# A change to a kernel

A Trainium2 kernel in raw Bass. Each change is traced through the code before it is run; then its result is given, and at the end why.

## The inputs

From the reference program:

~~~python
D_MODEL = 1024
BATCH = 1
SEQ = 2048
DEPTH = 1
DEC_BATCH = 8
DEC_SEQ = 8
PAST_LEN = 4096
PAGE_SIZE = 128
GLA_HEADS = 8
GLA_DK = 32
GLA_DV = 64
GLA_LOW_RANK = 16
GLA_GATE_NORM = 16.0
GLA_CHUNK = 64
SWA_HEADS = 8
SWA_KV_HEADS = 2
SWA_DIM = 64
WINDOW = 128
SWA_BLOCK = 128
MIX_WIDTH = GLA_HEADS * GLA_DV + SWA_HEADS * SWA_DIM
D_FF = -(-8 * D_MODEL // (3 * 256)) * 256
PLE_DIM = 256
EPS = 1e-6
IN_SPLITS = (GLA_HEADS * GLA_DK, GLA_HEADS * GLA_DK, GLA_HEADS * GLA_DV, GLA_HEADS * GLA_DV,
             GLA_LOW_RANK, SWA_HEADS * SWA_DIM, SWA_KV_HEADS * SWA_DIM, SWA_KV_HEADS * SWA_DIM)
D_IN = sum(IN_SPLITS)
kernel_name = "hymba_gla_swa_sink_alibi_decode_step"
_drawn_inputs = setup_inputs
def setup_inputs(seed: int = 0) -> dict:
    key = jax.random.key(seed)
    ks = jax.random.split(key, 24)
    f32 = jnp.float32
    def nrm(k, shape, scale):
        return jax.random.normal(k, shape, f32) * scale
    def gain(k, n):
        return 1.0 + 0.05 * jax.random.normal(k, (DEPTH, n), f32)
    w_buf = min(WINDOW, PAST_LEN)
    return {
        "x_prompt": nrm(ks[0], (BATCH, SEQ, D_MODEL), 1.0),
        "x_sample": nrm(ks[1], (DEC_BATCH, DEC_SEQ, D_MODEL), 1.0),
        "p_prompt": nrm(ks[2], (DEPTH, BATCH, SEQ, PLE_DIM), 1.0),
        "p_sample": nrm(ks[3], (DEPTH, DEC_BATCH, DEC_SEQ, PLE_DIM), 1.0),
        "state_gla": nrm(ks[4], (DEPTH, DEC_BATCH, GLA_HEADS, GLA_DK, GLA_DV), 0.5),
        "cache_swa_k": nrm(ks[5], (DEPTH, DEC_BATCH, w_buf, SWA_KV_HEADS, SWA_DIM), 1.0),
        "cache_swa_v": nrm(ks[6], (DEPTH, DEC_BATCH, w_buf, SWA_KV_HEADS, SWA_DIM), 1.0),
        "w_pre_mix": gain(ks[7], D_MODEL),
        "w_in": nrm(ks[8], (DEPTH, D_MODEL, D_IN), D_MODEL ** -0.5),
        "gla_gate_up": nrm(ks[9], (DEPTH, GLA_LOW_RANK, GLA_HEADS * GLA_DK), GLA_LOW_RANK ** -0.5),
        "gla_gate_b": nrm(ks[10], (DEPTH, GLA_HEADS * GLA_DK), 0.1),
        "gla_norm_w": gain(ks[11], GLA_DV),
        "swa_sinks": nrm(ks[12], (DEPTH, SWA_HEADS), 1.0),
        "w_out": nrm(ks[13], (DEPTH, MIX_WIDTH, D_MODEL), MIX_WIDTH ** -0.5),
        "w_post_mix": gain(ks[14], D_MODEL),
        "w_pre_ffn": gain(ks[15], D_MODEL),
        "w_gate": nrm(ks[16], (DEPTH, D_MODEL, D_FF), D_MODEL ** -0.5),
        "w_up": nrm(ks[17], (DEPTH, D_MODEL, D_FF), D_MODEL ** -0.5),
        "w_down": nrm(ks[18], (DEPTH, D_FF, D_MODEL), D_FF ** -0.5),
        "w_post_ffn": gain(ks[19], D_MODEL),
        "w_ple_gate": nrm(ks[20], (DEPTH, D_MODEL, D_MODEL), D_MODEL ** -0.5),
        "w_ple_proj": nrm(ks[21], (DEPTH, PLE_DIM, D_MODEL), PLE_DIM ** -0.5),
    }
def setup_inputs(seed=0):
    import zlib
    import numpy as np
    out = dict(_drawn_inputs(seed))
    spreads = {}
    factors = {'swa_sinks': 2.744}
    for name, (base, spread) in spreads.items():
        noise = np.random.default_rng([zlib.crc32(name.encode()), seed]).standard_normal(out[name].shape)
        drawn = base * np.exp(spread * noise) if base else spread * noise
        out[name] = __import__('jax').numpy.asarray(drawn.astype(out[name].dtype))
    for name, factor in factors.items():
        out[name] = (out[name] * factor).astype(out[name].dtype)
    return out
~~~

## The kernel

This version passes the check below. Parts that the changes do not touch are left out, as marked.

~~~python
from contextlib import ExitStack
import numpy as np
import concourse.bass as bass
from concourse import mybir
f32 = mybir.dt.float32
f32r = mybir.dt.float32r
u32 = mybir.dt.uint32
ACT = mybir.ActivationFunctionType
ALU = mybir.AluOpType
AX = mybir.AxisListType
P = 128
D_MODEL, SEQ, DEC_BATCH, DEC_SEQ, PLE_DIM, D_FF = 1024, 2048, 8, 8, 256, 2816
HEADS, DK, DV, LOW_RANK, KV_HEADS, SWA_DIM, WINDOW = 8, 32, 64, 16, 2, 64, 128
GATE_NORM, EPS = 16.0, 1e-6
CHUNKS = 4
LR_COLS, LR_SETS = 32, 4
PT = SEQ // CHUNKS
TILES = PT // P
NT = CHUNKS * TILES
DB = 2
NS = DEC_BATCH // DB
DT = DB * DEC_SEQ
# ... lines 23 to 28 left out
SCALE_G = DK ** -0.5
# ... lines 30 to 32 left out
LEVELS, DEC_LEVELS = 7, 3
SLOPES = [2.0 ** (-8.0 * (h + 1) / HEADS) for h in range(HEADS)]
ZQ, ZK, ZV, ZSQ, ZSK, ZSV, ZG, ZN = 0, 2, 4, 8, 12, 13, 14, 16
# ... lines 36 to 145 left out
SLOT, BEFORE, COUNT = [], [], []
# ... lines 147 to 200 left out
def tile_steps(kind, c, first, stride, tiles, gap=14):
    last = 0
    for i, t in enumerate(tiles):
        n = 16 if t < NT else 10
        off = gap * min(i, TILES) + 8 * max(0, i - TILES)
        for s in range(n):
            last = first + int((off + s) * stride)
            beside(kind, c, last, "tile", t, s)
    return last
# ... lines 210 to 298 left out
        self.sem, self.a, self.b = sem, a, b
    def at(self, t, k):
        return (t * self.a if t <= NT else NT * self.a + (t - NT) * self.b) + k
def level_index(t, l):
    return t * LEVELS + l if t < NT else NT * LEVELS + (t - NT) * DEC_LEVELS + l
def build(nc, A, O):
    ctx = ExitStack()
    with ctx:
        def sb(name, shape, dt=f32):
            return ctx.enter_context(nc.sbuf_tensor(name, shape, dt))
        def sem(name):
            return ctx.enter_context(nc.semaphore(name))
# ... lines 311 to 317 left out
        ident = sb("ident", [P, P])
        head_mask = sb("head_mask", [P, 4])
        pair_mask = sb("pair_mask", [P, 2])
        lev_mask = sb("lev_mask", [P, LEVELS, P // 2], u32)
# ... lines 322 to 331 left out
        S = sb("S", [P, 2, 4 * DV])
        Sd = sb("Sd", [P, DB, 2, 4 * DV])
        Sc = sb("Sc", [P, 2, DV])
        Sdc = sb("Sdc", [P, DB, 2, DV])
# ... lines 336 to 399 left out
        eg, ke, qe = r("eg", [P, 2, P]), r("ke", [P, 2, P]), r("qe", [P, 2, P])
# ... lines 401 to 406 left out
        sc = r("sc", [P, 2, 4, 2, P])
        pt = [sc[:, hf, :, :, :].rearrange("p m g k -> p (m g k)").rearrange("p (g n) -> p g n", g=2)
              for hf in range(2)]
        scd = put("R", sc_at, "scd", [P, P + DT])
        ptd = put("R", sc_at + 1024, "ptd", [P, 2 * P])
        ktok2 = put("R", sc_at + 4096, "ktok2", [P, DB, 2 * P])
# ... lines 413 to 420 left out
        ps = ctx.enter_context(nc.psum_tensor("ps", [P, 8, 512], f32))
# ... lines 422 to 429 left out
        def acc(g, c):
            return ps[:, 4 + 2 * (g % 2):6 + 2 * (g % 2), 0:HW] if wide(c) else ps[:, 5 + 2 * (g % 2), :]
        def banks(b, c, part=slice(0, P)):
            return ps[part, b:b + 2, 0:HW] if wide(c) else ps[part, b, :]
# ... lines 434 to 461 left out
        def spans(t):
            return [(0, slice(0, P))] if t < NT else \
                [(b, slice(DEC_SEQ * b, DEC_SEQ * b + DEC_SEQ)) for b in range(DB)]
        def split_blocks(ap, l):
            return ap.rearrange("p q (b two s) -> p q b two s", two=2, s=1 << l)
        def rows(g):
            return slice(DV * g, DV * g + DV)
        def score_bank(m, g):
            n = 2 * P * (m % 2)
            return ps[:, 4 + 2 * g, n:n + 2 * P].rearrange("p (h k) -> p h k", h=2)
        def head_mean(part, jj):
# ... lines 473 to 481 stand in the diff
        w_in = [sem(f"w_in{s}") for s in range(2)]
        w_hi, w_lod = sem("w_hi"), sem("w_lod")
        w_out = [sem(f"w_out{s}") for s in range(2)]
        w_parts = [sem(f"w_parts{s}") for s in range(3)]
        gd = sem("group_done")
        ev = [sem(f"evicted{s}") for s in range(2)]
        x_first = [sem(f"x_first{k}") for k in range(KM)]
        x_in = [sem(f"x_in{k}") for k in range(KM)]
        r_in = [sem(f"r_in{k}") for k in range(KM)]
        h_out = [sem(f"h_out{k}") for k in range(KM)]
        z_out = [sem(f"z_out{s}") for s in range(4)]
# ... lines 493 to 505 left out
        L, LD = LEVELS, DEC_LEVELS
        p_diff = Count(sem("p_diff"), 2 * L, 2 * LD)
# ... lines 508 to 516 left out
        v_lev = Count(sem("v_lev"), 3 * L, 3 * LD)
        v_put = Count(sem("v_put"), 2 * L, 2 * LD)
        v_den = Count(sem("v_den"), 2, 2)
        v_um = Count(sem("v_um"), 2, 2 * DB)
        a_q = Count(sem("a_q"), 0, 3)
        a_lev = Count(sem("a_lev"), L, LD)
        a_eg = Count(sem("a_eg"), 3, 1 + 2 * DB)
        a_vt = Count(sem("a_vt"), 1, 1)
        a_sv = Count(sem("a_sv"), 2, 2)
        a_kt = Count(sem("a_kt"), 1, 1)
        a_exp = Count(sem("a_exp"), HEADS + 1, 2)
        a_norm = Count(sem("a_norm"), HEADS, 1)
        a_pt = Count(sem("a_pt"), 4, 2)
# ... lines 530 to 532 left out
        t_lev = Count(sem("t_lev"), L, LD)
# ... lines 534 to 536 left out
        t_u = Count(sem("t_u"), 1, DB)
        t_pt = Count(sem("t_pt"), 2, 1)
# ... lines 539 to 577 left out
        loads = [(head_w[:], A["head_w"]), (ident[:], A["ident"]), (head_mask[:], A["head_mask"]),
# ... lines 579 to 584 left out
        def _(sp):
# ... lines 586 to 660 left out
            def load_state(s):
                sp.dma_start(vdec[:, :, :], A["cache_vr"][:, s * DB * P:(s + 1) * DB * P]
                             .rearrange("p (b n) -> p b n", b=DB)).then_inc(sv_in, 16)
                for hh in range(4):
                    r_ = slice(DK * hh, DK * hh + DK)
                    sp.dma_start(Sd[r_, :, :, DV * hh:DV * hh + DV].rearrange("p b q v -> p (b q) v"),
                                 A["state"][r_, s * DB * 2 * DV:(s + 1) * DB * 2 * DV]
                                 .rearrange("p (b v) -> p b v", v=DV)).then_inc(sv_in, 16)
                sp.dma_start(Sdc[:, :, :, :].rearrange("p b q v -> p (b q v)"),
                             A["state"][:, s * DB * 2 * DV:(s + 1) * DB * 2 * DV]).then_inc(sv_in, 16)
# ... lines 671 to 688 left out
            def tile(t, s):
# ... lines 690 to 699 left out
                if t == NT - 1:
# ... lines 701 to 703 left out
                    if s == 15:
                        sp.wait_ge(v_um.sem, v_um.at(t, 2))
                        sp.dma_start(O["state_p"], Sc[:, :, :]).then_inc(last_out, 16)
                if t >= NT:
# ... lines 708 to 711 left out
                    if s == 9:
                        sp.wait_ge(v_um.sem, v_um.at(t, 2 * DB))
                        sp.dma_start(O["state"][:, j * DB * 2 * DV:(j + 1) * DB * 2 * DV],
# ... lines 715 to 720 left out
            def step(what, *a):
# ... lines 722 to 731 left out
                elif what == "head" and a[2] == 0:
                    c, part, _ = a
                    if part == 0:
                        t = chunk_tiles(c)[-1]
                        sp.wait_ge(t_pv.sem, t_pv.at(t, 1))
                        sp.wait_ge(v_um.sem, v_um.at(t, 2 if t < NT else 2 * DB))
# ... lines 738 to 793 left out
        def _(gp):
# ... lines 795 to 828 left out
            def diagonal(t):
                w = tw(t)
                gp.wait_ge(a_sv.sem, a_sv.at(t, 1))
                if t_o.at(t, 0) > 0:
                    gp.wait_ge(t_o.sem, t_o.at(t, 0))
                TT(A_t[0:w, :, 0:w], ident[0:w, 0:w].rearrange("p (a i) -> p a i", a=1).broadcast_to([w, HEADS, w]),
                   lane(dsb[0:w, :], HEADS).broadcast_to([w, HEADS, w]), ALU.mult).then_inc(p_A.sem, 1)
            def queries(t):
# ... lines 837 to 840 left out
                TT(qe[:, :, 0:w], zs(t, ZQ, ZQ + 2), eg[:, :, 0:w], ALU.mult).then_inc(p_qe.sem, 1)
            def state(t):
                gp.wait_ge(t_o.sem, t_o.at(t, 1))
                gp.wait_ge(v_um.sem, v_um.at(t, 2))
                TT(S[:, :, :].rearrange("p q (h v) -> p q h v", h=4),
                   Sc[:, :, :].rearrange("p q (h v) -> p q h v", h=1).broadcast_to([P, 2, 4, DV]),
                   head_mask[:, :].rearrange("p (a h v) -> p a h v", a=1, v=1).broadcast_to([P, 2, 4, DV]), ALU.mult
# ... lines 848 to 888 left out
        def _(act):
# ... lines 890 to 896 left out
            def split(n):
# ... lines 898 to 903 left out
                A_(wh[s][:], w_raw[s][:], ACT.Copy).then_inc(w_hi, 1)
            def evict(n, i):
# ... lines 906 to 910 left out
                if u.kind == "z":
# ... lines 912 to 914 left out
                    A_(flat(zst[m % 4][:, 0:width(c)], c), acc(g, c), ACT.Copy, scale=scale).then_inc(ev[g % 2], 1)
                elif u.kind == "out":
                    A_(flat(mixO[:, m, 0:width(c)], c), acc(g, c), ACT.Copy).then_inc(ev[g % 2], 1)
# ... lines 918 to 922 left out
                elif u.kind == "dn":
                    if (16 * KM * c if not wide(c) else 0) > 0:
                        act.wait_ge(y_out, 16 * KM * c if not wide(c) else 0)
                    A_(flat(mF(c, m), c), acc(g, c), ACT.Copy).then_inc(ev[g % 2], 1)
                elif u.kind == "proj":
# ... lines 928 to 932 left out
                    A_(flat(dst, c), acc(g, c), ACT.Copy).then_inc(ev[g % 2], 1)
# ... lines 934 to 940 left out
            def late(c, f):
# ... lines 942 to 951 left out
                A_(dst[:, f % 4, :], tb[:, 0:width(c)], ACT.Copy, scale=0.5).then_inc(a_gh, 1)
# ... lines 953 to 986 left out
            def large(name, ks):
                kind, c = name[0], int(name[1])
                hi = split_at(name)[0]
                for k in ks:
# ... lines 991 to 999 left out
                    A_(hi[:, k, :], norm_src(name, k) if kind != "O" else mixO[:, k, 0:width(c)], ACT.Copy
# ... lines 1001 to 1007 left out
            def gate(c, s):
                n = width(c)
                if s == 1:
# ... lines 1011 to 1013 left out
                    A_(flat(ta[:, 0:n], c), banks(2 if wide(c) else 4, c), ACT.Copy
# ... lines 1015 to 1022 left out
            def head(c, part, s):
# ... lines 1024 to 1026 left out
                if s == 1:
                    if part == 0:
                        t = chunk_tiles(c)[-1]
                        act.wait_ge(t_pv.sem, t_pv.at(t, 1))
                        act.wait_ge(v_um.sem, v_um.at(t, 2 if t < NT else 2 * DB))
                        act.wait_ge(a_o.sem, a_o.at(t, 1))
                        act.wait_ge(v_put.sem, v_put.at(t, 2 * (L if t < NT else LD)))
# ... lines 1034 to 1052 left out
            def lev(t, l):
                i, w = level_index(t, l), tw(t)
                act.wait_ge(p_diff.sem, 2 * i + 2)
                A_(e_lev[i % 4][:, :, 0:w], e_lev[i % 4][:, :, 0:w], ACT.Exp, scale=1 / GATE_NORM
                   ).then_inc(a_lev.sem, 1)
            def ends(t):
                w = tw(t)
                act.wait_ge(p_gend.sem, p_gend.at(t, 1 if t < NT else DB))
                if v_um.at(t, 0) > 0:
                    act.wait_ge(v_um.sem, v_um.at(t, 0))
                if p_qe.at(t, 0) > 0:
                    act.wait_ge(p_qe.sem, p_qe.at(t, 0))
                A_(eg[:, :, 0:w], zs(t, ZG, ZG + 2), ACT.Exp, scale=1 / GATE_NORM).then_inc(a_eg.sem, 1)
# ... lines 1066 to 1071 left out
            def diagonal(t):
# ... lines 1073 to 1076 left out
                A_(dsb[0:w, :], ps[0:w, 3, P:P + HEADS], ACT.Copy).then_inc(a_sv.sem, 1)
                if t_pv.at(t, 0) > 0:
                    act.wait_ge(t_pv.sem, t_pv.at(t, 0))
                A_((vsp[t % 2] if t < NT else vdn)[0:w, :], ps[0:w, 3, 0:P], ACT.Copy).then_inc(a_sv.sem, 1)
            def values(t):
                w = tw(t)
                act.wait_ge(t_vt.sem, t_vt.at(t, 1))
                if t_o.at(t, 0) > 0:
                    act.wait_ge(t_o.sem, t_o.at(t, 0))
                A_(vtok[0:w, :], ps[0:w, 2, :], ACT.Copy).then_inc(a_vt.sem, 1)
            def by_token(t):
                w = tw(t)
                act.wait_ge(t_kt.sem, t_kt.at(t, 1))
# ... lines 1090 to 1096 stand in the diff
                    for g in range(2):
                        i = 2 * m + g
                        A_(sc[:, :, m, g, :], sc[:, :, m, g, :], ACT.Exp, bias=st[:, 3, i:i + 1],
                           accum_out=st[:, 5, i:i + 1]).then_inc(a_exp.sem, 1)
                if ms[-1] == 3:
                    A_(st[:, 6, :], st[:, 4, :], ACT.Exp).then_inc(a_exp.sem, 1)
            def normalise(t, ms):
                act.wait_ge(v_den.sem, v_den.at(t, 2))
                for m in ms:
                    for g in range(2):
                        i = 2 * m + g
                        A_(sc[:, :, m, g, :], sc[:, :, m, g, :], ACT.Copy, scale=st[:, 8, i:i + 1]
                           ).then_inc(a_norm.sem, 1)
# ... lines 1110 to 1116 stand in the diff
                A_(mixO[:, 0:4, tokens(t)], ps[:, 0, 0:4 * w].rearrange("p (j i) -> p j i", j=4), ACT.Copy
                   ).then_inc(a_o.sem, 1)
            def out_window(t):
                act.wait_ge(t_pv.sem, t_pv.at(t, 1))
                for b, r_ in spans(t):
                    n = 4 * (r_.stop - r_.start)
                    o = tokens(t).start
                    A_(mixO[:, 4:8, o + r_.start:o + r_.stop],
                       ps[:, 2, n * b:n * b + n].rearrange("p (m i) -> p m i", m=4), ACT.Copy).then_inc(a_pv.sem, 1)
            def prompt_tile(t, s):
                if s == 0:
                    lev(t, 0)
                    lev(t, 1)
                elif s == 2:
                    ends(t)
                    lev(t, 2)
                elif s == 3:
# ... lines 1134 to 1154 stand in the diff
            def sample_tile(t, s):
                j = t - NT
                if s == 0:
                    act.wait_ge(zt_in[0], zt_val(NT))
                    if t_sc.at(t, 0) > 0:
                        act.wait_ge(t_sc.sem, t_sc.at(t, 0))
                    A_(sqd[:, :].rearrange("p (b m i) -> p m b i", b=DB, m=4),
                       zs(t, ZSQ, ZSQ + 4).rearrange("p m (b i) -> p m b i", b=DB), ACT.Copy).then_inc(a_q.sem, 1)
                    act.wait_ge(kd_in, 32 * (j + 1))
                    for g in range(2):
                        A_(kdec[rows(g), :, g, P:P + DT],
                           zs(t, ZSK, ZSK + 1)[rows(g), :, :].broadcast_to([DV, DB, DT]), ACT.Copy
                           ).then_inc(a_q.sem, 1)
                    lev(t, 0)
                    lev(t, 1)
                elif s == 2:
                    diagonal(t)
                    ends(t)
                    lev(t, 2)
                elif s == 3:
                    values(t)
                    act.wait_ge(v_max.sem, v_max.at(t, 4))
                    A_(scd[:], scd[:], ACT.Exp, bias=st_dec[:, 1:2], accum_out=st_dec[:, 3:4]).then_inc(a_exp.sem, 1)
                    A_(st_dec[:, 4:5], st_dec[:, 2:3], ACT.Exp).then_inc(a_exp.sem, 1)
                elif s == 5:
                    by_token(t)
                    act.wait_ge(v_den.sem, v_den.at(t, 2))
                    A_(scd[:], scd[:], ACT.Copy, scale=st_dec[:, 7:8]).then_inc(a_norm.sem, 1)
                elif s == 7:
# ... lines 1184 to 1192 stand in the diff
                    squares(*a)
                elif what == "ln":
                    root(*a)
                elif what == "sp":
                    large(*a)
                elif what == "gate":
                    gate(*a)
                elif what == "head":
                    head(*a)
                elif what == "tile":
                    (prompt_tile if a[0] < NT else sample_tile)(*a)
                elif what == "psplit":
# ... lines 1205 to 1208 left out
                    A_(dst, src, ACT.Copy).then_inc(p_hi, 1)
# ... lines 1210 to 1228 left out
        def _(dve):
# ... lines 1230 to 1383 left out
            def decay(t, l):
                i, w = level_index(t, l), tw(t)
                s, n = 1 << l, tw(t) >> (l + 1)
                e = split_blocks(e_lev[i % 4][:, :, 0:w], l)
                dve.wait_ge(a_lev.sem, i + 1)
                if i >= 4:
                    dve.wait_ge(t_lev.sem, i - 3)
                V.tensor_tensor(kd[i % 4][:, :, 0:w], zs(t, ZK, ZK + 2), e_lev[i % 4][:, :, 0:w], ALU.mult
                                ).then_inc(v_lev.sem, 1)
                if l == 0:
                    dve.wait_ge(v_qm.sem, v_qm.at(t, 2))
                for q in range(2):
                    V.tensor_tensor(
                        qd[i % 4][:, q, :, 0:w // 2].rearrange("p h (b s) -> p h b s", s=s),
                        split_blocks(qm[:, q, :, 0:w], l)[:, :, :, 1, :],
                        e[:, q:q + 1, :, 1, :].broadcast_to([P, 2, n, s]), ALU.mult).then_inc(v_lev.sem, 1)
# ... lines 1400 to 1407 stand in the diff
                    dve.wait_ge(p_A.sem, p_A.at(t, 1))
                for r_ in range(2):
                    V.copy_predicated(
                        split_blocks(A_t[0:w, 4 * r_:4 * r_ + 4, 0:w], l)[:, :, :, 1, :],
                        lev_mask[0:w, l:l + 1, 0:w // 2].rearrange("p h (b s) -> p h b s", s=s)
                        .broadcast_to([w, 4, n, s]),
                        level_bank(r_, l, w).rearrange("p (h b s) -> p h b s", h=4, s=s)).then_inc(v_put.sem, 1)
            def scores(t, rnd):
                dve.wait_ge(t_sc.sem, t_sc.at(t, rnd + 1))
                if rnd == 0:
                    if t_pv.at(t, 0) > 0:
                        dve.wait_ge(t_pv.sem, t_pv.at(t, 0))
                for m in (2 * rnd, 2 * rnd + 1):
                    for g in range(2):
                        V.scalar_tensor_tensor(sc[:, :, m, g, :], dist[:, 0 if t else 1, :, :], -SLOPES[4 * g + m],
                                               score_bank(m, g), ALU.mult, ALU.add).then_inc(v_sc.sem, 1)
            def maxima(t):
                dve.wait_ge(v_sc.sem, v_sc.at(t, 8))
                V.tensor_reduce(st[:, 0, :], sc[:, :, :, :, :].rearrange("p h m g k -> p (m g) h k"), AX.XY, ALU.max
                                ).then_inc(v_max.sem, 1)
                dve.wait_ge(v_max.sem, v_max.at(t, 1))
                V.tensor_tensor(st[:, 2, :], st[:, 0, :], sinks[:], ALU.max).then_inc(v_max.sem, 1)
                dve.wait_ge(v_max.sem, v_max.at(t, 2))
                if a_exp.at(t, 0) > 0:
                    dve.wait_ge(a_exp.sem, a_exp.at(t, 0))
                V.tensor_scalar(st[:, 3, :], st[:, 2, :], -1.0, None, ALU.mult).then_inc(v_max.sem, 1)
                V.tensor_tensor(st[:, 4, :], sinks[:], st[:, 2, :], ALU.subtract).then_inc(v_max.sem, 1)
            def denominators(t):
                s_ = [st[:, i, :] for i in (5, 6, 7, 8)] if t < NT else [st_dec[:, i:i + 1] for i in (3, 4, 6, 7)]
                dve.wait_ge(a_exp.sem, a_exp.at(t, HEADS + 1 if t < NT else 2))
                V.tensor_tensor(s_[2], s_[0], s_[1], ALU.add).then_inc(v_den.sem, 1)
                dve.wait_ge(v_den.sem, v_den.at(t, 1))
                if a_norm.at(t, 0) > 0:
                    dve.wait_ge(a_norm.sem, a_norm.at(t, 0))
                V.reciprocal(s_[3], s_[2]).then_inc(v_den.sem, 1)
# ... lines 1443 to 1456 stand in the diff
                    masked_queries(t)
                elif s == 1:
                    scores(t, 0)
# ... lines 1460 to 1487 stand in the diff
                elif s == 1:
                    decay(t, 0)
                    decay(t, 1)
                elif s == 2:
                    dve.wait_ge(t_sc.sem, t_sc.at(t, 1))
                    if t_pv.at(t, 0) > 0:
                        dve.wait_ge(t_pv.sem, t_pv.at(t, 0))
                    if a_exp.at(t, 0) > 0:
                        dve.wait_ge(a_exp.sem, a_exp.at(t, 0))
                    V.tensor_tensor(scd[:], ps[:, 4, 0:P + DT], bias_dec[:], ALU.add).then_inc(v_sc.sem, 1)
                    dve.wait_ge(v_sc.sem, v_sc.at(t, 1))
                    V.reduce_max(st_dec[:, 0:1], scd[:], AX.X).then_inc(v_max.sem, 1)
                    dve.wait_ge(v_max.sem, v_max.at(t, 1))
                    V.tensor_tensor(st_dec[:, 5:6], st_dec[:, 0:1], sink_dec[:], ALU.max).then_inc(v_max.sem, 1)
                    dve.wait_ge(v_max.sem, v_max.at(t, 2))
                    V.tensor_scalar(st_dec[:, 1:2], st_dec[:, 5:6], -1.0, None, ALU.mult).then_inc(v_max.sem, 1)
                    V.tensor_tensor(st_dec[:, 2:3], sink_dec[:], st_dec[:, 5:6], ALU.subtract).then_inc(v_max.sem, 1)
                elif s == 3:
# ... lines 1506 to 1515 stand in the diff
                if what == "sq":
                    add_squares(*a)
                elif what == "newt":
                    newton(*a)
                elif what == "nm":
                    apply(*a)
                elif what == "sp":
                    small(*a)
                elif what == "gate":
                    gate(*a)
                elif what == "head":
# ... lines 1527 to 1564 left out
        def _(pe):
            MM, TR = nc.tensor.matmul, nc.tensor.transpose
# ... lines 1567 to 1574 left out
            def products(n, g, k, blk, kinds, first, last_):
                u = UNITS[n]
                xh, xl = operand(u)
                for x in kinds:
                    ww, xx = ((wh, xh), (wh, xl), (wl, xh))[x]
                    for hh, r_ in halves(u.c):
                        out = ps[:, 4 + 2 * (g % 2) + hh, 0:HW] if wide(u.c) else ps[:, 5 + 2 * (g % 2), :]
                        mm = MM(out, ww[SLOT[n]][:, blk * P:blk * P + P], xx[:, k, r_],
# ... lines 1583 to 1618 left out
            def dense(n, part):
# ... lines 1620 to 1636 left out
                for b in range(lo_, hi_):
# ... lines 1638 to 1651 left out
                    for x, (ww, xx) in enumerate(((wh, xh), (wh, xl), (wl, xh))):
                        for hh, r_ in halves(u.c):
                            out = ps[:, 4 + 2 * (g % 2) + hh, 0:HW] if wide(u.c) else ps[:, 5 + 2 * (g % 2), :]
                            last = MM(out, ww[SLOT[n]][:, w_], xx[:, kk, r_], start=(j == 0 and x == 0),
                                      stop=(j == len(ks) - 1 and x == 2))
                    if j == len(ks) - 1:
                        last.then_inc(gd, 1)
            def mean(name):
                c = int(name[1])
                pe.wait_ge(v_ss, ss_at(name, KM - 1))
                for hh, r_ in halves(c):
                    last = MM(ps[:, hh, 0:r_.stop - r_.start], mean_w[:], ssq[:, r_], start=True, stop=True)
                last.then_inc(t_mean, 1)
            def gate(c, s):
                if s == 0:
# ... lines 1667 to 1671 left out
                    for hh, r_ in halves(c):
                        for n in range(KM // LR_SETS):
                            for x, part in enumerate((hi, lo)):
                                for j in range(LR_SETS):
                                    k = n * LR_SETS + j
                                    last = MM(ps[LR_COLS * j:LR_COLS * (j + 1), b + hh, 0:r_.stop - r_.start],
                                              w_lr[:, k, :], part[:, k, r_].bitcast(f32), start=(n == 0 and x == 0),
                                              stop=(n == KM // LR_SETS - 1 and x == 1))
                    last.then_inc(t_lr, 1)
                if s in (2, 4):
# ... lines 1682 to 1686 left out
                    for hh, r_ in halves(c):
                        last = MM(ps[:, b + hh, 0:r_.stop - r_.start], gate_up[:, q * P:(q + 1) * P],
                                  ta[:, r_], start=True, stop=True)
                    last.then_inc(t_gate, 1)
            def head(c, part, s):
# ... lines 1692 to 1696 left out
                for j in range(4):
                    pe.wait_ge(h_sq, 2 * i + j // 2 + 1)
                    if part == 0 and j == 0:
                        pe.wait_ge(a_pv.sem, a_pv.at(t, 1 if t < NT else DB))
                    if part == 1 and j == 0:
                        pe.wait_ge(h_newt, 6 * (i - 1) + 4)
                    out = ps[:, j, :] if part == 0 else ps[:, j // 2, (j % 2) * SAMPLE:(j % 2 + 1) * SAMPLE]
                    last = MM(out, head_w[:], hsq[part][:, j, :], start=True, stop=True)
                    if j % 2:
                        last.then_inc(h_mean, 1)
            def level(t, l):
                i, w = level_index(t, l), tw(t)
# ... lines 1709 to 1717 stand in the diff
                for q in range(2):
                    for r_ in range(2):
                        last = MM(level_bank(r_, l, w)[:, q * 2 * rt:(q + 1) * 2 * rt].rearrange("p (h i) -> p h i", h=2),
                                  kd[i % 4][rows(r_), q, 0:w], qd[i % 4][rows(r_), q, :, 0:rt], start=True, stop=True)
                last.then_inc(t_lev.sem, 1)
            def prompt_scores(t, rnd):
                if rnd == 0:
                    if t == 0:
                        pe.wait_ge(consts_in, 16 * len(loads))
                    pe.wait_ge(zt_in[t % 2], zt_val(t))
                    if a_pt.at(t, 0) > 0:
                        pe.wait_ge(a_pt.sem, a_pt.at(t, 0))
# ... lines 1730 to 1732 left out
                        if t // TILES == 0:
                            pe.wait_ge(v_ga, 7)
                else:
                    pe.wait_ge(v_sc.sem, v_sc.at(t, 4))
                for m in (2 * rnd, 2 * rnd + 1):
                    for g in range(2):
                        last = MM(score_bank(m, g), zt[t % 2][rows(g), ZSQ + m, :], kw[t % 2][rows(g), :, :],
                                  start=True, stop=True)
                last.then_inc(t_sc.sem, 1)
            def first_groups(t):
                return (phase_done("z", 3) - 1, phase_done("z", 3) - 2) if t // TILES == 2 else ()
            def diagonal(t):
# ... lines 1745 to 1752 stand in the diff
                    last = MM(ps[0:w, 3, P:P + HEADS].rearrange("p (r q h) -> p q r h", r=2, q=2)[:, q, :, :],
                              qk[:, q, 0:w], head_mask[:].rearrange("p (r h) -> p r h", r=2), start=True, stop=True)
                last.then_inc(t_sv.sem, 1)
            def values(t):
                w = tw(t)
                if a_pv.at(t, 0) > 0:
                    pe.wait_ge(a_pv.sem, a_pv.at(t, 0))
                for j in range(4):
                    last = TR(ps[0:w, 2, j * P:(j + 1) * P], zs(t, ZV + j, ZV + j + 1)[:, 0, :], ident[:])
# ... lines 1762 to 1794 stand in the diff
                pe.wait_ge(v_put.sem, v_put.at(t, 2 * (L if t < NT else LD)))
                pe.wait_ge(p_qe.sem, p_qe.at(t, 1))
                if t < NT and p_s.at(t, 0) > 0:
                    pe.wait_ge(p_s.sem, p_s.at(t, 0))
                if a_o.at(t, 0) > 0:
                    pe.wait_ge(a_o.sem, a_o.at(t, 0))
                if t >= NT:
                    pe.wait_ge(sv_in, 96 * (t - NT + 1))
                for j in range(4):
                    out = ps[:, 0, j * w:(j + 1) * w]
                    q, r_ = j // 2, slice((j % 2) * P, (j % 2) * P + P)
                    for b, sp_ in spans(t):
                        s_ = S[:, q, r_] if t < NT else Sd[:, b, q, r_]
                        MM(out[:, sp_], s_, qe[:, q, sp_], start=(j == 0 and b == 0), stop=False)
                for j in range(4):
                    out = ps[:, 0, j * w:(j + 1) * w]
                    for hh in range(2):
                        hd_ = 2 * j + hh
                        last = MM(out[DV * hh:DV * hh + DV, :], vtok[0:w, hd_ * DV:(hd_ + 1) * DV],
                                  A_t[0:w, head_at(j, hh), 0:w], start=False,
                                  stop=(j == 3))
                last.then_inc(t_o.sem, 1)
            def out_window(t):
                pe.wait_ge(a_pt.sem, a_pt.at(t, 4))
                pe.wait_ge(v_um.sem, v_um.at(t, 2))
                v_ = [vsp[(t - 1) % 2], vsp[t % 2]]
                for hf in range(2):
                    for g in range(2):
                        last = MM(ps[rows(g), 2, :], v_[hf][:, rows(g)], pt[hf][:, g, :], start=(hf == 0),
                                  stop=(hf == 1))
                last.then_inc(t_pv.sem, 1)
            def prompt_tile(t, s):
                if s == 0:
                    prompt_scores(t, 0)
                elif s == 2:
                    diagonal(t)
                    values(t)
                elif s == 3:
# ... lines 1833 to 1851 stand in the diff
                    out_window(t)
            def sample_tile(t, s):
                if s == 1:
                    pe.wait_ge(a_q.sem, a_q.at(t, 3))
                    if a_pt.at(t, 0) > 0:
                        pe.wait_ge(a_pt.sem, a_pt.at(t, 0))
                    for b in range(DB):
                        for g in range(2):
                            i = 32 * (2 * b + g)
                            last = MM(ps[i:i + 32, 4, 0:P + DT], sqd[:, 32 * b:32 * b + 32], kdec[:, b, g, :],
# ... lines 1862 to 1885 stand in the diff
                        for g in range(2):
                            i = 32 * (2 * b + g)
                            MM(out[rows(g), :], vdec[:, b, rows(g)], ptd[:, i:i + 32], start=True, stop=False)
                            last = MM(out[rows(g), :], vdn[0:DT, rows(g)], ptd[0:DT, P + i:P + i + 32], start=False,
                                      stop=True)
                    last.then_inc(t_pv.sem, 1)
            def step(what, *a):
                if what == "mean":
                    mean(*a)
                elif what == "gate":
                    gate(*a)
                elif what == "head":
# ... lines 1898 to 1908 left out
def constants():
    part = np.arange(P)
    head_mask = (part[:, None] // DK == np.arange(4)[None]).astype(np.float32)
    lev = np.zeros((P, LEVELS, P // 2), np.uint32)
    r = np.arange(P // 2)
    for l in range(LEVELS):
        s = 1 << l
        block = r // s
        lev[:, l, :] = (part[:, None] // (2 * s) == block[None]) & (part[:, None] % (2 * s) < s)
# ... lines 1918 to 1933 left out
    return {
        "mean_w": np.full((P, P), 1 / D_MODEL, np.float32),
        "head_w": (part[:, None] // DV == part[None] // DV).astype(np.float32) / DV,
        "ident": np.eye(P, dtype=np.float32),
        "head_mask": head_mask,
        "pair_mask": (part[:, None] // DK % 2 == np.arange(2)[None]).astype(np.float32),
        "lev_mask": lev,
# ... lines 1941 to 1944 left out
def kernel(**inputs):
# ... lines 1946 to 1989 left out
    state = a["state_gla"][0].reshape(NS, DB, 2, 4, DK, DV)
# ... lines 1991 to 1993 left out
    arrays = {
# ... lines 1995 to 2005 left out
        "state": state.transpose(3, 4, 0, 1, 2, 5).reshape(P, NS * DB * 2 * DV),
# ... lines 2007 to 2013 left out
    outputs = {"y": (P, KM * TOTAL), "kv": (P, 2, P + SAMPLE), "state": (P, NS * DB * 2 * DV),
               "state_p": (P, 2, DV), "k_keep": (DEC_BATCH, P - DEC_SEQ, P), "v_keep": (DEC_BATCH, P - DEC_SEQ, P)}
# ... lines 2016 to 2031 left out
    state_s = o["state"].reshape(4, DK, NS, DB, 2, DV).transpose(2, 3, 4, 0, 1, 5)
    state_p = o["state_p"].reshape(4, DK, 2, DV).transpose(2, 0, 1, 3)
    return (y_prompt.reshape(1, SEQ, D_MODEL), y[-1][PT:].reshape(DEC_BATCH, DEC_SEQ, D_MODEL),
            state_p.reshape(1, 1, HEADS, DK, DV), prompt_kv[0], prompt_kv[1],
            state_s.reshape(1, DEC_BATCH, HEADS, DK, DV), sample_kv[0], sample_kv[1])
~~~

## The check

Each version is built for the chip and then run in the instruction-level simulator with its race detector on. The run must end, and the outputs must be finite and agree with the reference within bounds. A version can fail by a data race, a semaphore race, a deadlock, NaN or inf, wrong values, a read of memory that it has not written, or a refusal by the build. The simulator fills memory that was never written with NaN and refuses most reads of bytes that still belong to an earlier tile.

## Change 1, to the kernel above

~~~diff
--- before.py
+++ after.py
@@ -473,9 +473,15 @@
             return ps[:, jj, 0:2 * SAMPLE].rearrange("p (a n) -> p a n", a=2) if part else ps[:, 2 * jj:2 * jj + 2, :]
         def level_bank(r_, l, w):
             b = r_ + 2 if l == LEVELS - 1 else r_
-            return ps[0:w, b, 256 * (l % 2):256 * (l % 2) + 2 * w]
+            n = 256 * (l % 2) if w == P else 2 * w * l
+            return ps[0:w, b, n:n + 2 * w]
         def head_at(j, hh):
             return 4 * (j % 2) + 2 * (j // 2) + hh
+        def key_bank(hf, g):
+            return ps[:, g, :] if hf else ps[:, 4 + 2 * g, :]
+        def update_at(t, b, q):
+            n = 2 * DV * b + DV * q
+            return ps[:, 2 if t < NT else 6, n:n + DV]
         def lane(ap, n):
             return ap.rearrange("p (n a) -> p n a", a=1)
         first_in, consts_in, consts_set = sem("first_in"), sem("consts_in"), sem("consts_set")
@@ -1090,7 +1096,7 @@
                 if t < NT:
                     A_(ktok[:], ps[:, 3, 0:2 * P], ACT.Copy).then_inc(a_kt.sem, 1)
                 else:
-                    A_(ktok2[0:w, :, :].rearrange("p b n -> p (b n)"), ps[0:w, 3, :], ACT.Copy).then_inc(a_kt.sem, 1)
+                    A_(ktok2[0:w, :, :].rearrange("p b n -> p (b n)"), ps[0:w, 6, :], ACT.Copy).then_inc(a_kt.sem, 1)
             def exps(t, ms):
                 act.wait_ge(v_max.sem, v_max.at(t, 4))
                 for m in ms:
@@ -1110,7 +1116,7 @@
             def by_key(t, hf):
                 act.wait_ge(t_pt.sem, t_pt.at(t, hf + 1))
                 for g in range(2):
-                    A_(pt[hf][:, g, :], ps[:, 4 + 2 * g, :], ACT.Copy).then_inc(a_pt.sem, 1)
+                    A_(pt[hf][:, g, :], key_bank(hf, g), ACT.Copy).then_inc(a_pt.sem, 1)
             def out_gla(t):
                 w = tw(t)
                 act.wait_ge(t_o.sem, t_o.at(t, 1))
@@ -1134,21 +1140,21 @@
                     diagonal(t)
                     values(t)
                     lev(t, 3)
-                elif s == 5:
-                    by_token(t)
-                    exps(t, (0, 1))
                 elif s == 6:
                     lev(t, 4)
                     lev(t, 5)
+                    exps(t, (0, 1))
+                elif s == 7:
+                    by_token(t)
+                    lev(t, 6)
                     exps(t, (2, 3))
-                elif s == 7:
-                    lev(t, 6)
-                elif s == 8:
+                elif s == 9:
                     normalise(t, (0, 1))
-                elif s == 9:
+                elif s == 10:
                     normalise(t, (2, 3))
-                elif s in (11, 13):
-                    by_key(t, (s - 11) // 2)
+                elif s == 13:
+                    by_key(t, 0)
+                    by_key(t, 1)
                 elif s == 15:
                     out_gla(t)
                     out_window(t)
@@ -1184,9 +1190,8 @@
                     act.wait_ge(t_pt.sem, t_pt.at(t, 1))
                     A_(ptd[:, 0:P], ps[:, 4, 0:P], ACT.Copy).then_inc(a_pt.sem, 1)
                     A_(ptd[0:DT, P:2 * P], ps[0:DT, 4, P:2 * P], ACT.Copy).then_inc(a_pt.sem, 1)
-                elif s == 8:
+                elif s == 9:
                     out_gla(t)
-                elif s == 9:
                     out_window(t)
             def step(what, *a):
                 if what == "sq":
@@ -1400,8 +1405,7 @@
             def put_level(t, l):
                 i, w = level_index(t, l), tw(t)
                 s, n = 1 << l, tw(t) >> (l + 1)
-                levels = LEVELS if t < NT else DEC_LEVELS
-                dve.wait_ge(t_lev.sem, i + (2 if l % 2 == 0 and l + 1 < levels else 1))
+                dve.wait_ge(t_lev.sem, i + (DEC_LEVELS - l if t >= NT else 2 if l % 2 == 0 and l + 1 < LEVELS else 1))
                 if l:
                     dve.wait_ge(v_put.sem, 2 * i)
                 else:
@@ -1443,14 +1447,14 @@
             def update(t):
                 dve.wait_ge(a_eg.sem, a_eg.at(t, 1))
                 for b, r_ in spans(t):
-                    dve.wait_ge(t_u.sem, t_u.at(t, b + 1))
+                    dve.wait_ge(t_u.sem, t_u.at(t, 1 if t < NT else DB))
                     if t < NT and p_s.at(t, 0) > 0:
                         dve.wait_ge(p_s.sem, p_s.at(t, 0))
                     if t >= NT:
                         dve.wait_ge(sv_in, 96 * (t - NT + 1))
                     for q in range(2):
                         s_ = Sc[:, q, :] if t < NT else Sdc[:, b, q, :]
-                        V.scalar_tensor_tensor(s_, s_, eg[:, q, r_.stop - 1:r_.stop], ps[:, 2 + b, q * DV:(q + 1) * DV],
+                        V.scalar_tensor_tensor(s_, s_, eg[:, q, r_.stop - 1:r_.stop], update_at(t, b, q),
                                                ALU.mult, ALU.add).then_inc(v_um.sem, 1)
             def prompt_tile(t, s):
                 if s == 0:
@@ -1460,28 +1464,30 @@
                     decay(t, 0)
                 elif s == 2:
                     decay(t, 1)
+                elif s == 3:
+                    decay(t, 2)
                 elif s == 4:
-                    scores(t, 1)
-                    maxima(t)
-                    decay(t, 2)
-                elif s == 5:
                     put_level(t, 0)
                     put_level(t, 1)
                     decay(t, 3)
+                    scores(t, 1)
+                elif s == 5:
+                    maxima(t)
                 elif s == 7:
-                    denominators(t)
-                    update(t)
                     put_level(t, 2)
                     put_level(t, 3)
+                    decay(t, 4)
                 elif s == 8:
-                    decay(t, 4)
                     decay(t, 5)
                     decay(t, 6)
+                    denominators(t)
                 elif s == 10:
                     put_level(t, 4)
                     put_level(t, 5)
                 elif s == 11:
                     put_level(t, 6)
+                elif s == 13:
+                    update(t)
             def sample_tile(t, s):
                 if s == 0:
                     masked_queries(t)
@@ -1506,10 +1512,9 @@
                     decay(t, 2)
                 elif s == 4:
                     denominators(t)
-                    put_level(t, 0)
-                    put_level(t, 1)
-                elif s == 6:
-                    put_level(t, 2)
+                elif s == 5:
+                    for l in range(LD):
+                        put_level(t, l)
                 elif s == 7:
                     update(t)
             def step(what, *a):
@@ -1709,9 +1714,9 @@
                 rt = w // 2
                 pe.wait_ge(v_lev.sem, 3 * i + 3)
                 if l == LEVELS - 1:
-                    pe.wait_ge(v_um.sem, v_um.at(t, 2))
+                    pe.wait_ge(a_vt.sem, a_vt.at(t, 1))
                     pe.wait_ge(a_kt.sem, a_kt.at(t, 1))
-                elif l % 2 == 0 and i:
+                elif i and (l % 2 == 0 if t < NT else l == 0):
                     pe.wait_ge(v_put.sem, 2 * i)
                 if l == 0 and t:
                     pe.wait_ge(a_o.sem, a_o.at(t, 0))
@@ -1745,8 +1750,6 @@
                 w = tw(t)
                 if a_kt.at(t, 0) > 0:
                     pe.wait_ge(a_kt.sem, a_kt.at(t, 0))
-                if t > NT:
-                    pe.wait_ge(v_um.sem, v_um.at(t, 0))
                 TR(ps[0:w, 3, 0:P], zs(t, ZSV, ZSV + 1)[:, 0, :], ident[:])
                 pe.wait_ge(p_qk.sem, p_qk.at(t, 1))
                 for q in range(2):
@@ -1762,33 +1765,36 @@
                 last.then_inc(t_vt.sem, 1)
             def by_token(t):
                 pe.wait_ge(p_ke.sem, p_ke.at(t, 1 if t < NT else DB))
-                pe.wait_ge(a_sv.sem, a_sv.at(t, 2))
                 w = tw(t)
+                if t < NT:
+                    pe.wait_ge(a_sv.sem, a_sv.at(t, 2))
+                elif t > NT:
+                    pe.wait_ge(v_um.sem, v_um.at(t, 0))
                 for b, _ in spans(t):
                     for q in range(2):
-                        last = TR(ps[0:w, 3, (2 * b + q) * P:(2 * b + q + 1) * P],
+                        last = TR(ps[0:w, 3 if t < NT else 6, (2 * b + q) * P:(2 * b + q + 1) * P],
                                   ke[:, q, :] if t < NT else ke2[:, b, q, :], ident[:])
                 last.then_inc(t_kt.sem, 1)
             def update(t):
                 pe.wait_ge(a_kt.sem, a_kt.at(t, 1))
                 pe.wait_ge(a_vt.sem, a_vt.at(t, 1))
+                if t < NT:
+                    pe.wait_ge(v_put.sem, v_put.at(t, 2 * L))
                 w = tw(t)
                 for b, _ in spans(t):
                     for q in range(2):
                         for hh in range(4):
                             at, k_ = q * P + DK * hh, 4 * q + hh
                             lhs = ktok[:, at:at + DK] if t < NT else ktok2[0:w, b, at:at + DK]
-                            last = MM(ps[DK * hh:DK * hh + DK, 2 + b, q * DV:(q + 1) * DV], lhs,
+                            last = MM(update_at(t, b, q)[DK * hh:DK * hh + DK, :], lhs,
                                       vtok[0:w, k_ * DV:(k_ + 1) * DV], start=True, stop=True)
                     last.then_inc(t_u.sem, 1)
             def by_key(t, hf):
                 if hf == 0:
                     pe.wait_ge(a_norm.sem, a_norm.at(t, HEADS))
-                else:
-                    pe.wait_ge(a_pt.sem, a_pt.at(t, 2))
                 for g in range(2):
                     for m in range(4):
-                        last = TR(ps[:, 4 + 2 * g, m * P:(m + 1) * P], sc[:, hf, m, g, :], ident[:])
+                        last = TR(key_bank(hf, g)[:, m * P:(m + 1) * P], sc[:, hf, m, g, :], ident[:])
                 last.then_inc(t_pt.sem, 1)
             def out_gla(t):
                 w = tw(t)
@@ -1833,19 +1839,17 @@
                     prompt_scores(t, 1)
                     level(t, 0)
                     level(t, 1)
-                elif s == 4:
+                elif s == 6:
                     by_token(t)
-                elif s == 6:
-                    update(t)
                     level(t, 2)
                     level(t, 3)
                 elif s == 9:
                     level(t, 4)
                     level(t, 5)
                     level(t, 6)
-                elif s == 10:
+                elif s == 12:
+                    update(t)
                     by_key(t, 0)
-                elif s == 12:
                     by_key(t, 1)
                 elif s == 14:
                     out_gla(t)
@@ -1862,24 +1866,18 @@
                                       start=True, stop=True)
                     last.then_inc(t_sc.sem, 1)
                     diagonal(t)
-                elif s == 2:
                     values(t)
-                elif s == 3:
-                    level(t, 0)
-                    level(t, 1)
                 elif s == 4:
+                    for l in range(LD):
+                        level(t, l)
                     by_token(t)
-                elif s == 5:
-                    level(t, 2)
                 elif s == 6:
                     update(t)
                     pe.wait_ge(a_norm.sem, a_norm.at(t, 1))
                     TR(ps[:, 4, 0:P], scd[:, 0:P], ident[:])
                     TR(ps[0:DT, 4, P:2 * P], scd[:, P:P + DT], ident[:]).then_inc(t_pt.sem, 1)
-                elif s == 7:
+                elif s == 8:
                     out_gla(t)
-                elif s == 8:
-                    pe.wait_ge(v_um.sem, v_um.at(t, 2 * DB))
                     pe.wait_ge(a_pt.sem, a_pt.at(t, 2))
                     for b in range(DB):
                         out = ps[:, 2, 32 * b:32 * b + 32]
~~~

### Trace

1. The hunks, in diff order.
   - `level_bank` packs sample levels at `2 * w * l`. New `key_bank` is bank 4/6 for half 0 and bank 0/1 for half 1. New `update_at` is bank 2 (prompt) or bank 6 (sample).
   - ACT: sample `by_token` reads bank 6, `by_key` uses `key_bank`, and prompt steps move (`by_token` 7, both `by_key` 13). Sample `out_gla` moves to 9.
   - DVE: `put_level` sample wait, `update` wait and operand, and prompt and sample step order.
   - PE: level 6 waits `a_vt` instead of `v_um`. Sample levels wait for `v_put` only at l = 0. `diagonal` loses its `v_um` wait, `by_token` gains one, and `update` gains `v_put`. `by_key` loses its `a_pt` wait. Steps move, and the sample window loses its `v_um` wait.

2. Sample level columns. DT = 2*8 = 16, so 2w = 32 and l = 0, 1, 2 give columns 0, 32, 64, ending at 96 inside the bank. Could DVE read a bank that PE is still writing? `put_level` waits `i + (DEC_LEVELS - l)`, which is base+3 for each l, so all three levels are finished. The next tile's level 0 waits `v_put` 2i. This closes.

3. Sample update in bank 6. Transposes fill b, q = 0..3 times 128 = 512 columns, and ACT copies them to `ktok2`. PE `update` waits `a_kt.at(t, 1)`, then writes columns 0, 64, 128, 192. DVE waits `t_u` at DB = 2, so no matmul is still writing the bank it reads. The next sample's `by_token` waits `v_um.at(t, 0)`. For t = 16, bank 6 last held tile 15's half-0 keys, and `out_window(15)` on PE waited `a_pt.at(t, 4)`. Head work on ACT waits `v_um` at 2*DB before `h_sq` can release PE's head matmuls. The dropped `diagonal` and window waits guarded banks 2 and 3, which sample updates no longer use. This closes.

4. Level 6, banks 2 and 3, columns 0..255. Bank 2 held the value transposes and bank 3 the key transposes, closed by `a_vt` and `a_kt`. The prompt update then writes bank 2 columns 0..127 after `v_put.at(t, 2 * L)`, 14 increments in each prompt tile, so `put_level(6)` has read. `out_window` waits `v_um.at(t, 2)` before overwriting bank 2. `diagonal(t+1)` rewrites bank 3 after PE passed `out_gla(t)`, which waited for every put. This closes.

5. Could the new order deadlock? Prompt chain: PE 3 levels 0,1; DVE 4 puts 0,1 and decay 3; PE 6 levels 2,3; DVE 7 puts 2,3; DVE 8 decays 5,6 and denominators; PE 9 levels 4 to 6; DVE 10 and 11 puts; PE 12 update and keys; ACT and DVE 13. `decay(6)` needs `t_lev` i-3, covered by PE 6. Denominators need nine `a_exp`, issued by ACT at 6 and 7 after `maxima` at DVE 5. Normalise is at 9 and 10.
   Sample chain: decay 2 is at DVE 3, levels and transposes at PE 4, and puts at DVE 5. ACT 5 copies and normalises after DVE 4, PE 6 updates, DVE 7 reads. The overlapping tile's `values` at PE step 1 waits `a_pv` from the earlier tile, whose matmuls PE issued at the previous offset. No cycle shows in the printed waits.

6. Half-1 keys on entry. `by_key(t, 1)` writes all 512 columns of banks 0 and 1 at PE step 12. Are levels 4 and 5 still being read there? `update(t)`, just ahead on PE, waited for all 14 puts. The previous `out_gla` result left bank 0 by `a_o`, awaited at level 0. Half 0 in banks 4 and 6 waits `a_norm`, after all scores were read. Entry closes, and dropping the `a_pt` wait between halves is sound because the banks are disjoint.

7. Half-1 keys on exit. ACT at step 13 reads `key_bank(1, 0)`, which is `ps[:, 0, :]`, in `A_(pt[hf][:, g, :], key_bank(hf, g), ACT.Copy).then_inc(a_pt.sem, 1)`. This is the third `a_pt` increment of the tile. PE at step 14 calls `out_gla(t)` before `out_window(t)`, and `out_gla` writes `ps[:, 0, j * w:(j + 1) * w]`, w = 128, all 512 columns of bank 0.
   What holds those matmuls until ACT has read? The waits of `out_gla` are printed:
   - `v_put.at(t, 2L)`: already met at PE step 12, ahead of the key transposes.
   - `p_qe.at(t, 1)`: Pool's product of queries and `eg`, which uses none of the window scores.
   - `p_s.at(t, 0)`: the previous tile's state.
   - `a_o.at(t, 0)`: the previous tile's eviction.
   - `sv_in`: only for sample tiles.
   None counts the third copy. The first wait to do so is `pe.wait_ge(a_pt.sem, a_pt.at(t, 4))` in `out_window`, behind the `out_gla` matmuls in PE's stream.

8. Numbers for t = 0: `a_pt` must reach 3 for bank 0 to be free and 4 for bank 1. `out_gla(0)` can start with `a_pt` at 0, as long as `v_put` is 14 and `p_qe` is 1. The two `p_s` and `a_o` guards are skipped because their thresholds are 0. For t = 7 they are about tile 6. For t = 15 the same list applies. In the old layout both halves used banks 4 and 6, so `out_gla` into bank 0 needed no such wait.

9. Does step spacing order them? Steps 12, 13 and 14 are only places in separate instruction streams; the Trainium skill's architecture page says engines run in parallel and synchronise only through semaphores. Does the next tile's `prompt_scores` wait help? It waits `a_pt.at(t+1, 0)`, but `tile_steps` adds tile t's step 14 before tile t+1's step 0. Dense work between steps 12 and 14 may wait on an `ev` that ACT raises after its key copy. That placement is left out, so an incidental order cannot be excluded, but nothing printed supplies one.

10. Consequence. PE writes bank 0 while ACT may be reading it, in the same quadrants. The Trainium skill's PSUM page says the hardware does not arbitrate this: it raises a collision, and colliding reads mostly return wrong data. A late copy would also put GLA sums into `pt[1]`, but the unordered pair is met before any value check.

11. Weighing. Sample bank 6, level packing, level 6 and step order all close by named waits. The exit of the half-1 keys from bank 0 does not: an ACT read and PE writes with no printed semaphore between them in every prompt tile. The forecast is a data race on PSUM bank 0, with the residual doubt that an unprinted eviction wait happens to order it.

Verdict before the run: it fails with a data race (chance of passing: 20 in 100).

### Result

The version failed with a data race.

~~~text
PsumBankConflict: PSUM bank conflict (core 0): Activation READ(ps) and the earlier PE WRITE(ps) both use PSUM bank 0, partitions 0-31, and nothing orders them: the earlier instruction is PE instruction #639 and engine Activation is only synchronized with PE instructions through #623.
Prior Instruction I-12321 :  PE Matmult out=[dt.float32@ps_set+384:[[4096, 128], [1, 128]]] in=[dt.float32@qe_105_set+128:[[256, 128], [1, 128]], dt.float32@S_set+384:[[512, 128], [1, 128]]] start_tensor_calc=False stop_tensor_calc=False tile_size=(128, 128) tile_position=(0, 0) 
Current Instruction I-3799 : ACT Activation wait:S[t_pt]>=2 out=[dt.float32@sc_111_set+1024:[[2048, 128], [1, 512]]] in=[dt.float32@ps_set:[[4096, 128], [1, 512]], 0, 1, 0] func=ActivationFunctionType.Copy  update:S[a_pt]++1
~~~

## Trying a fix

Step 7 found this fault. PE #639 is an `out_gla` state product with `S` and `qe`; Activation, the half-1 copy waiting `t_pt` at 2, reads bank 0 and knows PE only through #623. `out_gla` must wait for the tile's third `a_pt`.

~~~diff
--- before.py
+++ after.py
@@ -1801,4 +1801,6 @@
                 pe.wait_ge(v_put.sem, v_put.at(t, 2 * (L if t < NT else LD)))
                 pe.wait_ge(p_qe.sem, p_qe.at(t, 1))
+                if t < NT:
+                    pe.wait_ge(a_pt.sem, a_pt.at(t, 3))
                 if t < NT and p_s.at(t, 0) > 0:
                     pe.wait_ge(p_s.sem, p_s.at(t, 0))
~~~

The third `a_pt` increment follows the bank 0 copy, so no `out_gla` matmul can overlap that read. Both key halves are already transposed in PE's stream and ACT copies them before its own `out_gla`, so no cycle appears; `out_window` already asks for four. Bank 1 is next written by PE after that wait. The fourth increment follows the counted third on ACT. The remaining risk is a hidden conflict with left-out work. Chance of passing: 84 in 100.

The patched version passed the check.

The patched version passed, which confirms that counting the third `a_pt` increment closes the reported pair and that no further fault shows; it was not run on a chip. The patch cures the fault with no surplus order: it gives up only the overlap of prompt `out_gla` with the bank 0 copy, which was the fault, and keeps the whole change. Calling `out_window(t)` before `out_gla(t)` at PE step 14 would be another place, untested.

## Why change 1 failed

The rule is that two engines' accesses to the same quadrants of one PSUM bank must be ordered, whichever columns each touches. Here it is write after read: the PE write must be ordered after the other engine's last read there, by a wait that counts that read or an increment ordered after it. It comes from the new `key_bank`, which puts half-1 keys into a bank that `out_gla` writes next. Before the change both halves used banks 4 and 6, away from `out_gla`'s output. On a chip, the Trainium skill's PSUM page says, such collisions are not arbitrated and colliding reads mostly return wrong data (not run).

The trace in hindsight. The forecast of a data race was right. Step 7 decided it, and step 8's numbers hold.

Two steps rested on left-out lines: step 3, for the order between ACT's `v_um` wait and `h_sq`, and step 9, for where dense work falls. The result settles step 9's doubt for the reported pair: nothing orders the two, so no eviction wait held the write back until the copy.

The patched version passed with the sample bank 6, level packing and step order unchanged.

To carry over. When a change moves a PSUM result into another bank, list the next writer of the new bank and check that its own waits, or earlier ones on its engine, count the last read of the moved result or an increment ordered after that read; a wait placed after that writer's matmuls comes too late.
